# A change to a kernel

A Trainium2 kernel in raw Bass for eight cores. Each change is traced through the code before it is run; then its result is given, and at the end why.

## The inputs

From the reference program:

~~~python
D_MODEL = 1024
BATCH = 8
SEQ = 2048
DEPTH = 1
DEC_BATCH = 128
DEC_SEQ = 4
CONV_DIM = D_MODEL
CONV_WIDTH = 31
SSM_EXPAND = 2
SSM_DIM = SSM_EXPAND * D_MODEL
SSM_HEAD_DIM = 64
SSM_HEADS = SSM_DIM // SSM_HEAD_DIM
SSM_GROUPS = 8
SSM_STATE = 128
SSM_CONV_WIDTH = 4
SSM_CHUNK = 128
SSM_XBC = SSM_DIM + 2 * SSM_GROUPS * SSM_STATE
IN_SIZES = (CONV_DIM, CONV_DIM, CONV_DIM, SSM_DIM, SSM_XBC, SSM_HEADS, D_MODEL, D_MODEL)
IN_PROJ_DIM = 3 * CONV_DIM + SSM_DIM + SSM_XBC + SSM_HEADS + 2 * D_MODEL
EPS = 1e-6
def setup_inputs(seed: int = 0) -> dict:
    key = jax.random.key(seed)
    ks = jax.random.split(key, 26)
    f32 = jnp.float32
    def nrm(k, shape, s):
        return jax.random.normal(k, shape, f32) * s
    dt0 = jnp.exp(jax.random.uniform(ks[19], (DEPTH, SSM_HEADS), f32,
                                     minval=math.log(1e-3), maxval=math.log(1e-1)))
    return {
        'x_prompt': nrm(ks[0], (BATCH, SEQ, D_MODEL), 1.0),
        'x_sample': nrm(ks[1], (DEC_BATCH, DEC_SEQ, D_MODEL), 1.0),
        'c_prompt': nrm(ks[2], (BATCH, D_MODEL), 1.0),
        'c_sample': nrm(ks[3], (DEC_BATCH, D_MODEL), 1.0),
        'state_conf_conv': nrm(ks[4], (DEPTH, DEC_BATCH, CONV_WIDTH - 1, CONV_DIM), 1.0),
        'state_ssm_conv': nrm(ks[5], (DEPTH, DEC_BATCH, SSM_CONV_WIDTH - 1, SSM_XBC), 1.0),
        'state_ssm': nrm(ks[6], (DEPTH, DEC_BATCH, SSM_HEADS, SSM_HEAD_DIM, SSM_STATE), 0.1),
        'w_ada': nrm(ks[7], (DEPTH, D_MODEL, 3 * D_MODEL), 0.1 * D_MODEL ** -0.5),
        'b_ada': nrm(ks[8], (DEPTH, 3 * D_MODEL), 0.01),
        'g_pre': 1.0 + nrm(ks[9], (DEPTH, D_MODEL), 0.01),
        'g_post': 1.0 + nrm(ks[10], (DEPTH, D_MODEL), 0.01),
        'w_in': nrm(ks[11], (DEPTH, D_MODEL, IN_PROJ_DIM), D_MODEL ** -0.5),
        'conf_dw_w': nrm(ks[12], (DEPTH, CONV_WIDTH, CONV_DIM), CONV_WIDTH ** -0.5),
        'conf_dw_b': nrm(ks[13], (DEPTH, CONV_DIM), 0.01),
        'conf_ln_g': 1.0 + nrm(ks[14], (DEPTH, CONV_DIM), 0.01),
        'conf_ln_b': nrm(ks[15], (DEPTH, CONV_DIM), 0.01),
        'w_conf_out': nrm(ks[16], (DEPTH, CONV_DIM, D_MODEL), CONV_DIM ** -0.5),
        'ssm_dw_w': nrm(ks[17], (DEPTH, SSM_CONV_WIDTH, SSM_XBC), SSM_CONV_WIDTH ** -0.5),
        'ssm_dw_b': nrm(ks[18], (DEPTH, SSM_XBC), 0.01),
        'ssm_dt_bias': dt0 + jnp.log(-jnp.expm1(-dt0)),
        'ssm_a_log': jnp.log(jax.random.uniform(ks[20], (DEPTH, SSM_HEADS), f32, minval=1.0, maxval=16.0)),
        'ssm_d': 1.0 + nrm(ks[21], (DEPTH, SSM_HEADS), 0.01),
        'ssm_norm_g': 1.0 + nrm(ks[22], (DEPTH, SSM_DIM), 0.01),
        'w_ssm_out': nrm(ks[23], (DEPTH, SSM_DIM, D_MODEL), SSM_DIM ** -0.5),
        'w_o': nrm(ks[24], (DEPTH, D_MODEL, D_MODEL), D_MODEL ** -0.5),
    }
~~~

## The kernel

This version passes the check below. Parts that the changes do not touch are left out, as marked.

~~~python
import contextlib
import numpy as np
import concourse.bass as bass
import concourse.mybir as mybir
from concourse.bass_utils import run_bass_kernel_spmd
F32 = mybir.dt.float32
BF16 = mybir.dt.bfloat16
AF = mybir.ActivationFunctionType
ALU = mybir.AluOpType
D = 1024
NCORE = 8
SEQ = 2048
NT = SEQ + 64
# ... lines 14 to 17 left out
PC_CDW, PC_SDW, PC_GPRE, PC_GPOST, PC_BADA, PC_CDWB, PC_LNG, PC_LNB, PC_SDWB, PC_NG = (
# ... lines 19 to 24 left out
    def up(self, *key):
        self.n += self.step
        self.at[key] = self.n
        return self.sem, self.step
# ... lines 29 to 39 left out
def v3(ap, a):
    return ap.rearrange("p (a b) -> p a b", a=a)
def s16(ap):
    return ap.rearrange("p (a b) -> p a b", a=16)
# ... lines 44 to 47 left out
def blk(k):
    return slice(512 * k, 512 * k + 512) if k < NB else slice(SEQ, NT)
# ... lines 50 to 53 left out
def build_pass(known):
# ... lines 55 to 57 left out
    def tally(name, step=1):
        t = Tally(stack.enter_context(nc.semaphore(name)), step, None if known is None else known[name])
# ... lines 60 to 63 left out
    def din(name, shape):
        return nc.dram_tensor(name, list(shape), F32, kind="ExternalInput").ap()
    def dout(name, shape):
        return nc.dram_tensor(name, list(shape), F32, kind="ExternalOutput").ap()
# ... lines 68 to 74 stand in the diff
    w_wg = din("w_wg", [8, 128, 6144])
    w_c1 = din("w_c1", [8, 128, 2048])
    w_c2 = din("w_c2", [8, 128, 3072])
    w_wo = din("w_wo", [2, 128, 4096])
    st_conf = din("st_conf", [16, 30, D])
    st_cT = din("st_cT", [8, 128, 16, 30])
    st_xT = din("st_xT", [8, 128, 192])
    st_h = din("st_h", [16, 2048, 128])
    st_hT = din("st_hT", [8, 4, 128, 1024])
# ... lines 84 to 92 left out
    def sb(name, shape, dtype, place):
        n = 1
        for d_ in shape[1:]:
            n *= d_
        off = (place[0] + 31) // 32 * 32
        place[0] = off + n * (4 if dtype == F32 else 2)
        assert place[0] <= 229344, (name, place[0])
        return nc.alloc_sbuf_tensor_at(name, list(shape), dtype, offset=off)[:]
    ps = [stack.enter_context(nc.psum_tensor("ps%d" % i, [128, 512], F32))[:] for i in range(8)]
    def psb(i):
# ... lines 103 to 111 stand in the diff
    wdt = sb("wdt", [128, 8, 32], BF16, r0)
    epsb = sb("epsb", [128, 1], F32, r0)
    ssx = sb("ssx", [128, 3, 4], F32, r0)
    ssd = sb("ssd", [128, 4, 5], F32, r0)
    dts = sb("dts", [64, 6, 32], F32, r0)
    xtail = sb("xtail", [128, 8, 4, 3], F32, r0)
    yn_s = sb("yn_s", [128, 16, 64], BF16, r0)
    hT = sb("hT", [128, 8, NT], BF16, r0)
    v = sb("v", [128, 8, NT], BF16, r0)
    v0 = r0[0] - 8 * NT * 2
# ... lines 122 to 135 stand in the diff
    pa1 = [x0 + NT * 4]
# ... lines 137 to 146 stand in the diff
    a_up = pa[0]
    upad = [sb("upad%d" % i, [128, 30 + SEQ], BF16, pa) for i in range(2)]
    ups = [sb("ups%d" % i, [128, 16, 34], BF16, pa) for i in range(2)]
# ... lines 150 to 154 left out
    pb = [x0]
# ... lines 156 to 158 left out
    Dg = sb("Dg", [128, 4, 4, 128], BF16, pb)
    xdt = [sb("xdt%d" % i, [128, 4, 256], BF16, pb) for i in range(2)]
# ... lines 161 to 168 stand in the diff
    ytok = [sb("ytok%d" % i, [128, 4, 256], BF16, pb) for i in range(2)]
    HTbf = [sb("HTbf%d" % i, [128, 256], BF16, pb) for i in range(2)]
# ... lines 171 to 216 left out
    pe_done, act_done, dve_done, pool_done = tally("pe_done"), tally("act_done"), tally("dve_done"), tally("pool_done")
# ... lines 218 to 273 left out
    def bch(t, u, c, width):
        g, s = divmod(u, 4)
        return t[:, 4 * s + c, 4 * g:4 * g + 4].unsqueeze(2).broadcast_to([128, 4, width])
# ... lines 277 to 282 left out
    with nc.Block() as block:
        @block.tensor
        def _(e):
            SET = ((0, 1, 2), (5, 6, 7))
# ... lines 287 to 297 left out
            def pro(k):
                if k < NB:
# ... lines 300 to 305 left out
                    for q in range(4):
                        bank = (SET[k % 2] + (3 + k % 2,))[q]
# ... lines 308 to 318 left out
            def proj(m):
# ... lines 320 to 327 left out
                if m == 5:
                    e.wait_ge(*act_done["dend"])
                    e.wait_ge(*act_done["dend_s"])
# ... lines 331 to 336 left out
            def taps(m):
# ... lines 338 to 344 left out
                bank = ps[3 + m % 2]
                for tap in range(31):
                    if k < NB:
                        ins = e.matmul(bank, lhsT=Dc[cc % 2][:, tap, :], rhs=upad[cc % 2][:, 512 * k + tap:512 * k + tap + 512],
                                       start=(tap == 0), stop=(tap == 30))
                    else:
                        ins = e.matmul(s16(bank[:, 0:64]), lhsT=Dc[cc % 2][:, tap, :], rhs=ups[cc % 2][:, :, tap:tap + 4],
# ... lines 352 to 357 left out
            for m in range(40):
                if m + 1 < 5:
                    pro(m + 1)
                if m == 4:
# ... lines 362 to 367 left out
                                     start=(kc == 0), stop=(kc == 7))
                    for kc in range(8):
# ... lines 370 to 379 stand in the diff
                    proj(m + 1)
                if m != 4:
                    taps(m)
            for k in range(5):
                for cc in range(8):
# ... lines 385 to 387 left out
                    e.matmul(ps[5][:, 0:wid(k)], lhsT=onesb, rhs=ysq[cc % 2][:, 0, 0:wid(k)], start=(cc == 0), stop=(cc == 7))
                    e.matmul(ps[6][:, 0:wid(k)], lhsT=onesb, rhs=ysq[cc % 2][:, 1, 0:wid(k)], start=(cc == 0),
                             stop=(cc == 7)).then_inc(*pe_done.up("stat", k, cc))
            def item(k, u, j):
                g, s = divmod(u, 4)
                w = v3(wtile("wg", g), 8)
# ... lines 394 to 396 left out
                bank = ps[pp_bank(k, u, j)]
# ... lines 398 to 403 left out
                else:
                    c0_ = 128 * j + (512 if k == "z" else 0)
                    for kc in range(8):
                        ins = e.matmul(bank, lhsT=w[:, kc, c0_:c0_ + 128], rhs=hT[:, kc, blk(s)], start=(kc == 0), stop=(kc == 7))
                ins.then_inc(*pe_done.up(k, u, j))
            def btok(u):
# ... lines 410 to 412 left out
                for c in range(4):
                    ins = e.transpose(psb(4)[:, c * 128:(c + 1) * 128], xact[u % 2][:, 2, c * 128:(c + 1) * 128], identb)
# ... lines 415 to 421 left out
            def xtok(u):
                e.wait_ge(*dve_done["cbm", u])
                for c in range(4):
                    for j in range(2):
# ... lines 426 to 438 stand in the diff
                if n:
                    e.wait_ge(*dve_done["ytok", n - 1])
                for h in range(4):
                    e.matmul(ps[7][:, h * 64:(h + 1) * 64], lhsT=MT[c % 2][:, h, :], rhs=xdt[u % 2][:, c, h * 64:(h + 1) * 64],
# ... lines 443 to 451 left out
            def epi(u, part):
                if part == 0:
                    e.wait_ge(*pp_free("pyt", u, 0))
                    e.wait_ge(*dve_done["ytok", 4 * u + 3])
                    bank = v3(psb(pp_bank("pyt", u, 0)), 2)
                    for j in range(2):
                        for c in range(4):
                            ins = e.transpose(bank[:, j, c * 128:(c + 1) * 128], ytok[u % 2][:, c, j * 128:(j + 1) * 128], identb)
# ... lines 460 to 593 left out
        def _(e):
            SET = ((0, 1, 2), (5, 6, 7))
            e.wait_ge(*kf_in["kf"])
            e.activation(out=scT, in_=scT, func=AF.Silu).then_inc(*act_done.up("scT"))
            e.activation(out=a_bc, in_=a_bc, func=AF.Exp).then_inc(*act_done.up("a_bc"))
            e.wait_ge(*pool_done["ones"])
            def rms(k, np_):
                w = 4 if k < NB else 1
                e.wait_ge(*dve_done["ss", k])
                e.activation(out=ssx[0:np_, 1, 0:w], in_=ssx[0:np_, 0, 0:w], func=AF.Ln, bias=epsb[0:np_, :], scale=1.0 / D).then_inc(
                    *act_done.up("ln", k))
                e.wait_ge(*act_done["ln", k])
                e.activation(out=ssx[0:np_, 2, 0:w], in_=ssx[0:np_, 1, 0:w], func=AF.Exp, scale=-0.5).then_inc(*act_done.up("rs", k))
            def pro(k):
# ... lines 608 to 612 left out
                for q in range(4):
                    bank = (SET[k % 2] + (3 + k % 2,))[q]
                    e.wait_ge(*pe_done["xt", k, q])
                    for kc in (2 * q, 2 * q + 1):
                        ins = e.activation(out=hT[:, kc, blk(k)], in_=psb(bank)[:, (kc % 2) * 512:(kc % 2) * 512 + 512], func=AF.Identity,
                                           bias=modT[:, kc, 0:1], scale=G_all[:, kc, 0:1])
                ins.then_inc(*act_done.up("hT", k))
            def gates(m):
                cc, k = divmod(m, 5)
# ... lines 622 to 627 left out
            def conv_out(m):
                cc, k = divmod(m, 5)
                e.wait_ge(*pe_done["taps", m])
                e.activation(out=ycv[:, cc, blk(k)], in_=ps[3 + m % 2][:, 0:wid(k)], func=AF.Identity,
                             bias=prm[:, PC_CDWB + cc:PC_CDWB + cc + 1],
                             scale=0.5 if k < NB else 1.0).then_inc(*act_done.up("ycv", m))
            pro(0)
            gates(0)
            for m in range(40):
                if m + 1 < 5:
# ... lines 638 to 647 stand in the diff
                    e.activation(out=ecv, in_=v3(ps[5], 16), func=AF.Exp)
                    e.activation(out=cdv, in_=v3(ps[7], 16), func=AF.Exp)
                    e.activation(out=e_s, in_=ps[6][0:64, 32:64], func=AF.Exp).then_inc(*act_done.up("ec"))
                    e.wait_ge(*dve_done["dendd"])
                    e.activation(out=dendv, in_=dendv, func=AF.Exp).then_inc(*act_done.up("dend"))
                    e.activation(out=dend_s, in_=dend_s, func=AF.Exp).then_inc(*act_done.up("dend_s"))
# ... lines 654 to 666 left out
            def root(k):
                e.wait_ge(*dve_done["var", k])
                e.activation(out=mst[:, 1, 0:wid(k)], in_=mst[:, 1, 0:wid(k)], func=AF.Ln, bias=epsb).then_inc(*act_done.up("lnv", k))
                e.wait_ge(*act_done["lnv", k])
                e.activation(out=mst[:, 1, 0:wid(k)], in_=mst[:, 1, 0:wid(k)], func=AF.Exp, scale=-0.5).then_inc(*act_done.up("rstdv", k))
# ... lines 672 to 683 left out
            def item(k, u, j):
                g, s = divmod(u, 4)
                bank = ps[pp_bank(k, u, j)]
                e.wait_ge(*pe_done[k, u, j])
                if k == "p":
                    if s == 3:
                        e.activation(out=xtail[:, g, j, :], in_=bank[:, 509:512], func=AF.Copy)
                    if u >= 1:
                        e.wait_ge(*pool_done["hin", u - 1])
                    e.activation(out=xpad[u % 2][:, j, 3:515], in_=bank, func=AF.Copy).then_inc(*act_done.up("ev", "p", u, j))
                elif k == "c":
                    if u >= 2 and j < 2:
                        e.wait_ge(*dve_done["t1", u - 2])
                    col = PC_SDWB + CH(g, j)
                    e.activation(out=xact[u % 2][:, j, :], in_=bank, func=AF.Silu, bias=prm[:, col:col + 1]).then_inc(
                        *act_done.up("ev", "c", u, j))
                else:
                    if u >= 2:
                        e.wait_ge(*pool_done["yg", u - 2])
                    e.activation(out=zs[u % 2][:, j, :], in_=bank, func=AF.Silu).then_inc(*act_done.up("ev", "z", u, j))
            def decay(u, c):
                n = 4 * u + c
# ... lines 706 to 712 stand in the diff
                    e.wait_ge(*pe_done["py", n - 2])
                if u % 4 == 0 and c == 0:
# ... lines 715 to 718 left out
            def epi(u, part):
# ... lines 720 to 726 left out
                else:
# ... lines 728 to 730 left out
                    e.activation(out=rstd, in_=ps[pp_bank("pms", u, 0)], func=AF.Ln, bias=epsb, scale=1.0 / 256.0).then_inc(
                        *act_done.up("ev", "pms", u, 0))
                    e.wait_ge(*act_done["ev", "pms", u, 0])
                    e.activation(out=rstd, in_=rstd, func=AF.Exp, scale=-0.5).then_inc(*act_done.up("rstd", u))
            def step(g, k, i):
# ... lines 736 to 743 left out
                elif k == "c":
# ... lines 745 to 748 left out
                    for j in range(4):
                        col = PC_SDWB + CH(g, j)
                        ins = e.activation(out=xact_s[:, j, :], in_=ps[2][:, 64 * j:64 * j + 64], func=AF.Silu, bias=prm[:, col:col + 1])
                    ins.then_inc(*act_done.up("xact_s", g))
                elif k == "b2":
# ... lines 754 to 757 left out
                    e.activation(out=E_s.rearrange("p a b -> p (a b)"), in_=ps[2][0:64, 0:256], func=AF.Exp).then_inc(*act_done.up("E_s", g))
                    e.activation(out=cdc, in_=ps[2][:, 256:288], func=AF.Exp).then_inc(*act_done.up("cdc", g))
# ... lines 760 to 764 left out
                elif k == "ms":
# ... lines 766 to 768 left out
                    e.activation(out=rs_s, in_=ps[2][:, 0:64], func=AF.Ln, bias=epsb, scale=1.0 / 256.0).then_inc(*act_done.up("rsl", g))
                    e.wait_ge(*act_done["rsl", g])
                    e.activation(out=rs_s, in_=rs_s, func=AF.Exp, scale=-0.5).then_inc(*act_done.up("rs_s", g))
            for n in range(-1, 33):
                for s in range(8):
# ... lines 774 to 791 left out
                    if n + 1 < 32 and s == 5:
                        e.wait_ge(*pe_done["ptb", n + 1])
                        e.activation(out=Btok[(n + 1) % 2], in_=v3(psb(4)[:, 0:512], 4), func=AF.Copy).then_inc(*act_done.up("Btok", n + 1))
# ... lines 795 to 812 left out
            for i in range(17):
# ... lines 814 to 825 left out
                e.activation(out=ssd[0:np_, i % 4, 3:4], in_=ssd[0:np_, i % 4, 2:3], func=AF.Ln, bias=epsb[0:np_, :], scale=1.0 / D).then_inc(
                    *act_done.up("oln", i))
                e.wait_ge(*act_done["oln", i])
                e.activation(out=ssd[0:np_, i % 4, 4:5], in_=ssd[0:np_, i % 4, 3:4], func=AF.Exp, scale=-0.5).then_inc(*act_done.up("ors", i))
        @block.vector
        def _(e):
            SET = ((0, 1, 2), (5, 6, 7))
# ... lines 833 to 836 left out
            def pro(k):
# ... lines 838 to 850 left out
                else:
# ... lines 852 to 858 left out
                    e.tensor_tensor(out=g4(st4), in0=psb(0)[:, 0:512].rearrange("p (a b c) -> p a b c", a=8, b=16),
                                    in1=G_all[:, :, 1:17].unsqueeze(3).broadcast_to([128, 8, 16, 4]), op=ALU.mult).then_inc(*dve_done.up("st4"))
                    e.wait_ge(*dve_done["st4"])
                    e.tensor_tensor(out=g4(hT[:, :, SEQ:NT]), in0=g4(st4), in1=modT[:, 0:8, 1:17].unsqueeze(3).broadcast_to([128, 8, 16, 4]),
                                    op=ALU.add).then_inc(*dve_done.up("hTs"))
            def diag(cc):
# ... lines 865 to 867 left out
                e.tensor_tensor(out=Dc[cc % 2], in0=identb.unsqueeze(1).broadcast_to([128, 31, 128]),
                                in1=prm[:, c0_:c0_ + 241:8].unsqueeze(2).broadcast_to([128, 31, 128]), op=ALU.mult).then_inc(*dve_done.up("dc", cc))
            def glu(m):
# ... lines 871 to 882 left out
                else:
# ... lines 884 to 886 left out
                    ins = e.tensor_scalar(out=ups[cc % 2][:, :, 30:34], in0=s16(utail[:, cc, 30:94]), scalar1=0.5, scalar2=None, op0=ALU.mult)
# ... lines 888 to 892 left out
            e.tensor_tensor(out=modT[:, 0:16, :], in0=v3(ps[6][:, 0:272], 16), in1=prm[:, PC_BADA:PC_BADA + 16].unsqueeze(2).broadcast_to([128, 16, 17]),
                            op=ALU.add).then_inc(*dve_done.up("modT", 0))
            e.wait_ge(*dve_done["modT", 0])
            e.scalar_tensor_tensor(out=G_all, in0=modT[:, 8:16, :], scalar=1.0,
                                   in1=prm[:, PC_GPRE:PC_GPRE + 8].unsqueeze(2).broadcast_to([128, 8, 17]),
                                   op0=ALU.add, op1=ALU.mult).then_inc(*dve_done.up("G_all"))
            for m in range(40):
# ... lines 900 to 902 left out
                if m == 4:
                    e.wait_ge(*pe_done["ada", 11])
                    e.tensor_tensor(out=modT[:, 16:24, :], in0=v3(ps[7][:, 272:408], 8),
                                    in1=prm[:, PC_BADA + 16:PC_BADA + 24].unsqueeze(2).broadcast_to([128, 8, 17]), op=ALU.add).then_inc(
                        *dve_done.up("modT", 1))
                    e.wait_ge(*pe_done["dt"])
# ... lines 909 to 915 stand in the diff
                    e.scalar_tensor_tensor(out=dt_s, in0=dtm_s, scalar=0.0, in1=dt_s, op0=ALU.max, op1=ALU.add).then_inc(*dve_done.up("dt"))
# ... lines 917 to 931 stand in the diff
            e.tensor_scalar(out=utail, in0=utail, scalar1=0.5, scalar2=None, op0=ALU.mult).then_inc(*dve_done.up("utail"))
            def moments(k):
# ... lines 934 to 941 left out
                e.scalar_tensor_tensor(out=mst[:, 1, 0:w], in0=ps[6][:, 0:w], scalar=1.0 / D, in1=mst[:, 1, 0:w], op0=ALU.mult,
                                       op1=ALU.subtract).then_inc(*dve_done.up("var", k))
            def norm(k):
                w = wid(k)
                for cc in range(8):
                    e.tensor_tensor(out=ycv[:, cc, blk(k)], in0=ycv[:, cc, blk(k)], in1=mst[:, 0, 0:w], op=ALU.subtract).then_inc(
# ... lines 948 to 958 left out
            for k in range(5):
                moments(k)
                norm(k)
# ... lines 962 to 973 stand in the diff
                e.wait_ge(*dve_done["cbm", u])
                if n >= 2:
                    e.wait_ge(*pe_done["py", n - 2])
                e.tensor_tensor(out=MT[c % 2], in0=Et[c % 2], in1=cbm[:, c:c + 1, :].broadcast_to([128, 4, 128]), op=ALU.mult).then_inc(
                    *dve_done.up("MT", n))
            def back(u, c):
                n = 4 * u + c
                e.wait_ge(*pe_done["py", n])
                if n:
                    e.wait_ge(*dve_done["ytok", n - 1])
                e.tensor_tensor(out=hq(ytmp), in0=hq(ps[7][:, 256:512]), in1=bch(ecv, u, c, 64), op=ALU.mult).then_inc(*dve_done.up("ytmp", n))
# ... lines 985 to 987 left out
                e.tensor_tensor(out=HT[u // 4 % 2], in0=Hd, in1=ps[3][:, 0:256], op=ALU.add).then_inc(*dve_done.up("H", n))
# ... lines 989 to 991 left out
                e.tensor_tensor(out=ytok[u % 2][:, c, :], in0=ytmp, in1=ps[7][:, 0:256], op=ALU.add).then_inc(*dve_done.up("ytok", n))
            def skip(u):
# ... lines 994 to 997 left out
                pb_ = v3(psb(pp_bank("pyt", u, 0)), 2)
                for j in range(2):
                    ins = e.scalar_tensor_tensor(out=yg[:, j, :], in0=xact[u % 2][:, j, :], scalar=D_fm[:, 2 * g + j:2 * g + j + 1],
                                                 in1=pb_[:, j, :], op0=ALU.mult, op1=ALU.add)
                ins.then_inc(*dve_done.up("t1", u))
                dve_done.also("ev", "pyt", u, 0)
            def ynorm(u):
# ... lines 1005 to 1008 left out
                for j in range(2):
                    col = PC_NG + 2 * g + j
# ... lines 1011 to 1013 left out
            def step(g, k, i):
                b4 = lambda t, w: t[:, 4 * g:4 * g + 4].unsqueeze(2).broadcast_to([64, 4, w])
                if k == "x":
# ... lines 1017 to 1022 left out
                    e.tensor_tensor(out=hq(xdtd_s), in0=hq(xdt_s), in1=b4(dend_s, 64), op=ALU.mult).then_inc(*dve_done.up("xdtd_s", g))
                elif k == "b1":
# ... lines 1025 to 1030 left out
                    e.tensor_tensor(out=MT_s, in0=E_s, in1=cb_s.unsqueeze(1).broadcast_to([64, 4, 64]), op=ALU.mult).then_inc(*dve_done.up("MT_s", g))
# ... lines 1032 to 1036 left out
                elif k == "Y":
                    e.wait_ge(*pe_done["Y", "s", g, i])
                    if i:
                        e.wait_ge(*dve_done["ya", g, i - 1])
                        e.tensor_tensor(out=yts, in0=yts, in1=ps[2][0:64, 0:256], op=ALU.add).then_inc(*dve_done.up("ya", g, i))
# ... lines 1042 to 1045 left out
                    if i == 3:
# ... lines 1047 to 1050 left out
                        e.tensor_tensor(out=yk, in0=yts, in1=yacc, op=ALU.add).then_inc(*dve_done.up("yk", g))
                elif k == "S":
# ... lines 1053 to 1055 left out
                    e.tensor_tensor(out=h, in0=h, in1=ps[2], op=ALU.add).then_inc(*dve_done.up("S", g, i))
                elif k == "yt":
# ... lines 1058 to 1060 left out
                    for j in range(2):
                        ins = e.scalar_tensor_tensor(out=yg_s[:, j, :], in0=xact_s[:, j, :], scalar=D_fm[:, 2 * g + j:2 * g + j + 1],
                                                     in1=psb(2)[:, j * 64:j * 64 + 64], op0=ALU.mult, op1=ALU.add)
# ... lines 1064 to 1066 left out
                elif k == "ms":
                    e.wait_ge(*act_done["rs_s", g])
                    for j in range(2):
                        col = PC_NG + 2 * g + j
# ... lines 1071 to 1086 stand in the diff
                                back(n, 1)
                            mt(n, s)
                        if s in (1, 5, 7):
                            back(n, s // 2)
                    if s == 1 and n >= 1:
                        skip(n - 1)
# ... lines 1093 to 1100 stand in the diff
                                e.wait_ge(*dve_done["MT", 4 * n + 3])
                            e.tensor_tensor(out=cbm, in0=v3(ps[4], 4), in1=tri.unsqueeze(1).broadcast_to([128, 4, 128]), op=ALU.mult).then_inc(
                                *dve_done.up("cbm", n + 1))
                        if s == 7:
                            e.wait_ge(*pe_done["ptx", n + 1])
                            e.tensor_tensor(out=ahq(xdt[(n + 1) % 2]), in0=psb(4).rearrange("p (a h q) -> p a h q", a=4, h=4),
                                            in1=bcall(dtv, n + 1, 64), op=ALU.mult).then_inc(*dve_done.up("xdt", n + 1))
# ... lines 1108 to 1110 left out
            for m in range(80):
                dc, k = divmod(m % 40, 5)
                if m == 41:
                    e.wait_ge(*pe_done["mg", 39])
                    gp = prm[:, PC_GPOST:PC_GPOST + 8]
                    e.tensor_tensor(out=ggr, in0=modT[:, 16:24, 0:1].broadcast_to([128, 8, 128]), in1=gp.unsqueeze(2).broadcast_to([128, 8, 128]),
                                    op=ALU.mult)
                    e.tensor_tensor(out=g4(ggr_s), in0=modT[:, 16:24, 1:17].unsqueeze(3).broadcast_to([128, 8, 16, 4]),
                                    in1=gp.unsqueeze(2).unsqueeze(3).broadcast_to([128, 8, 16, 4]), op=ALU.mult).then_inc(*dve_done.up("ggr"))
# ... lines 1120 to 1123 left out
            for i in range(17):
# ... lines 1125 to 1127 left out
                e.tensor_tensor(out=s_[:, 2:3], in0=s_[:, 0:1], in1=s_[:, 1:2], op=ALU.add).then_inc(*dve_done.up("oss", i))
# ... lines 1129 to 1136 left out
        @block.gpsimd
        def _(e):
            e.dma_start(out=KB, in_=kb).then_inc(*kb_in.up("kb"))
# ... lines 1140 to 1146 stand in the diff
            e.memset(epsb, EPS).then_inc(*pool_done.up("ones"))
            for i in range(2):
# ... lines 1149 to 1164 left out
            def taps4(g):
                for j in (2, 3, 0, 1):
# ... lines 1167 to 1169 left out
                    e.tensor_tensor(out=Dg[:, j], in0=identb.unsqueeze(1).broadcast_to([128, 4, 128]),
                                    in1=prm[:, c0_:c0_ + 97:32].unsqueeze(2).broadcast_to([128, 4, 128]), op=ALU.mult).then_inc(
                        *pool_done.up("dg", g, j))
            def halo(u):
                if u >= 2:
                    e.wait_ge(*pe_done["c", u - 2, 1])
                if u % 4 == 0:
                    e.memset(xpad[u % 2][:, :, 0:3], 0.0).then_inc(*pool_done.up("hin", u))
# ... lines 1178 to 1189 stand in the diff
                    e.wait_ge(*pool_done["HT0", u // 4])
                if n:
                    e.wait_ge(*dve_done["H", n - 1])
                e.tensor_tensor(out=hq(Hd), in0=hq(HT[u // 4 % 2]), in1=bch(cdv, u, c, 64), op=ALU.mult).then_inc(*pool_done.up("Hd", n))
# ... lines 1194 to 1197 left out
            def masked_b(g, q):
# ... lines 1199 to 1201 left out
                e.tensor_tensor(out=Bm, in0=Bt_s.unsqueeze(1).broadcast_to([64, 4, 128]),
                                in1=seqm[:, 4 * q:4 * q + 4].unsqueeze(2).broadcast_to([64, 4, 128]), op=ALU.mult).then_inc(*pool_done.up("Bm", g, q))
                e.wait_ge(*h0f_in[q % 2][g, q])
                e.wait_ge(*act_done["cdc", g])
                for j in range(2):
                    h = h0f[q % 2][:, j]
                    ins = e.tensor_tensor(out=h, in0=h, in1=cdc[:, 16 * j + 4 * q:16 * j + 4 * q + 4].unsqueeze(2).broadcast_to([128, 4, 128]),
                                          op=ALU.mult)
                ins.then_inc(*pool_done.up("hsc", g, q))
            def sample(g, s, b):
                if (b, s) == (0, 0):
# ... lines 1213 to 1216 left out
                    e.tensor_copy(out=dtaB.rearrange("p j (h q) -> p (j h) q", h=2),
                                  in_=dta_s[:, 4 * g:4 * g + 4].unsqueeze(2).broadcast_to([64, 4, 64])).then_inc(*pool_done.up("R1_s", g))
# ... lines 1219 to 1225 left out
                elif (b, s) == (0, 7):
# ... lines 1227 to 1229 left out
                    e.tensor_tensor(out=Cm, in0=xact_s[:, 3, :].unsqueeze(1).broadcast_to([128, 16, 64]), in1=bmk, op=ALU.mult).then_inc(
# ... lines 1231 to 1245 left out
                    masked_b(g, 3)
                elif (b, s) == (3, 4) and g + 1 < 8:
# ... lines 1248 to 1254 stand in the diff
            e.dma_start(out=hist_s.rearrange("p a b c -> p (a b c)"), in_=st_xT[0]).then_inc(*hist_in.up(0))
            old(0, 0)
            old(0, 1)
            for n in range(-1, 33):
                for s in range(8):
# ... lines 1260 to 1268 stand in the diff
                            if g + 2 < 8:
                                fetch("wg", g + 2)
# ... lines 1271 to 1274 left out
                        if n % 4 == 3 and s == 6 and n < 31:
                            zero_state(n // 4 + 1)
# ... lines 1277 to 1284 stand in the diff
                                e.wait_ge(*pe_done["pst", 4 * n + 3])
                            e.tensor_tensor(out=ahq(xdtd), in0=ahq(xdt[(n + 1) % 2]), in1=bcall(dendv, n + 1, 64), op=ALU.mult).then_inc(
# ... lines 1287 to 1299 left out
            for dc in range(8):
                for k in range(5):
                    m = 40 + 5 * dc + k
                    e.wait_ge(*dve_done["mg", m])
                    e.tensor_tensor(out=merged[:, dc, blk(k)], in0=merged[:, dc, blk(k)], in1=sgc[m % 2][:, 0:wid(k)], op=ALU.add).then_inc(
# ... lines 1305 to 1310 left out
            for i in range(17):
# ... lines 1312 to 1314 left out
                e.tensor_tensor(out=ot[i % 4][0:np_, :], in0=ot[i % 4][0:np_, :], in1=xo[i % 4][0:np_, :], op=ALU.add).then_inc(
# ... lines 1316 to 1413 left out
def packed_constants(inp):
    i = np.arange(128)
    t = np.arange(64)
    same = t[:, None] // 4 == t[None, :] // 4
    kf = np.zeros((128, K_N), np.float32)
    kf[:, K_ID:K_ID + 128] = np.eye(128)
# ... lines 1420 to 1423 left out
    kf[:, K_PRM:K_PRM + 488] = np.concatenate(rows, axis=0).T
    kf[:, K_DTB:K_DTB + 32] = inp["ssm_dt_bias"][0]
    kf[:, K_A:K_A + 32] = inp["ssm_a_log"][0]
    kf[:, K_D:K_D + 16] = np.repeat(inp["ssm_d"][0].reshape(16, 2).T, 64, axis=0)
# ... lines 1428 to 1437 stand in the diff
    f = np.ascontiguousarray
    w = inp["w_in"][0]
    def piece(cols):
        return cols.reshape(-1, 128, cols.shape[1]).transpose(1, 0, 2)
    def flat(*tiles):
        return np.concatenate([piece(t).reshape(128, -1) for t in tiles], axis=1)
    def cols(off, i, n=128):
        return w[:, off + n * i:off + n * i + n]
    kf, kb = packed_constants(inp)
    shared = dict(kb=kb, w_dt=f(piece(w[:, OFF_DT:OFF_DT + 32])))
    shared["w_ada"] = f(np.stack([piece(inp["w_ada"][0][:, 256 * i:256 * i + 256]) for i in range(12)]))
    shared["w_wc"] = f(np.stack([flat(np.concatenate([cols(o, i) for o in (OFF_VAL, OFF_GLU, OFF_GATE)], axis=1)) for i in range(8)]))
    shared["w_wg"] = f(np.stack([flat(np.concatenate([cols(OFF_XS, i, 256), cols(OFF_B, i), cols(OFF_C, i), cols(OFF_Z, i, 256)], axis=1))
                                 for i in range(8)]))
    shared["w_c1"] = f(np.stack([flat(inp["w_conf_out"][0][:, 128 * i:128 * i + 128], cols(OFF_MC, i)) for i in range(8)]))
    shared["w_c2"] = f(np.stack([flat(inp["w_ssm_out"][0][:, 128 * i:128 * i + 128], cols(OFF_MS, i)) for i in range(8)]))
    shared["w_wo"] = f(np.stack([flat(inp["w_o"][0][:, 512 * i:512 * i + 512]) for i in range(2)]))
    maps = []
    for c in range(NCORE):
        s = slice(16 * c, 16 * c + 16)
# ... lines 1458 to 1502 left out
~~~

## The check

Each version is built for the chip and then run in the instruction-level simulator with its race detector on. The run must end, and the outputs must be finite and agree with the reference within bounds. A version can fail by a data race, a semaphore race, a deadlock, NaN or inf, wrong values, a read of memory that it has not written, or a refusal by the build. The simulator fills memory that was never written with NaN and refuses most reads of bytes that still belong to an earlier tile.

## Change 1, to the kernel above

~~~diff
--- before.py
+++ after.py
@@ -68,7 +68,7 @@
     xp = din("xp", [SEQ, D])
     xs_in = din("xs", [64, D])
     kf = din("kf", [128, K_N])
-    kb = din("kb", [128, 1280])
+    kb = din("kb", [128, 1408])
     w_dt = din("w_dt", [128, 8, 32])
     w_ada = din("w_ada", [12, 128, 8, 256])
     w_wc = din("w_wc", [8, 128, 3072])
@@ -103,9 +103,11 @@
         return ps[i].bitcast(BF16)
     r0 = [16512]
     KF = sb("KF", [128, K_N], F32, r0)
-    KB = sb("KB", [128, 1280], BF16, r0)
-    identb, sutb, bmk = KB[:, 0:128], KB[:, 128:256], s16(KB[:, 256:1280])
-    onesf = sb("onesf", [128, 128], F32, r0)
+    KB = sb("KB", [128, 1408], BF16, r0)
+    identb, trib, bmk = KB[:, 0:128], KB[:, 128:256], s16(KB[:, 256:1280])
+    negm = KB[:, 1280:1408]
+    dth = sb("dth", [128, 16, 32], BF16, r0)
+    dtl = sb("dtl", [128, 16, 32], BF16, r0)
     onesb = sb("onesb", [128, 128], BF16, r0)
     modT = sb("modT", [128, 24, 17], F32, r0)
     G_all = sb("G_all", [128, 8, 17], F32, r0)
@@ -122,14 +124,14 @@
     RB0 = r0[0]
     r0[0] += 24576
     c0 = r0[0]
-    dt_all = sb("dt_all", [128, 6, 16, 32], F32, r0)
+    dt_all = sb("dt_all", [128, 5, 16, 32], F32, r0)
     x0 = r0[0]
     identf, tri, sutf = KF[:, K_ID:K_ID + 128], KF[:, K_TRI:K_TRI + 128], KF[:, K_SUT:K_SUT + 128]
     prm = KF[:, K_PRM:K_PRM + 488]
     dtb_bc, a_bc, D_fm = KF[:, K_DTB:K_DTB + 32], KF[:, K_A:K_A + 32], KF[:, K_D:K_D + 16]
     scT = v3(KF[:, K_CT:K_CT + 136], 8)
     bdtri, samem, seqm = KF[0:64, K_BD:K_BD + 64], KF[0:64, K_SAME:K_SAME + 64], KF[0:64, K_SEQ:K_SEQ + 16]
-    dtv, dtav, ecv, cdv, dendv, dtalv = (dt_all[:, i] for i in range(6))
+    dtv, ecv, cdv, dendv, ncum = (dt_all[:, i] for i in range(5))
     dt_s, dta_s, e_s, dend_s, dtm_s, dtn_s = (dts[:, i] for i in range(6))
     pa = [x0]
     ycv = sb("ycv", [128, 8, NT], F32, pa)
@@ -137,10 +139,10 @@
     wa = [sb("wa%d" % i, [128, 8, 256], F32, pa1) for i in range(3)]
     xt = [sb("xt%d" % i, [128, 1024], F32, pa1) for i in range(4)]
     xn = sb("xn", [128, 4, 1024], BF16, pa1)
+    dtav = sb("dtav", [128, 16, 32], F32, list(pa1))
     xst = sb("xst", [64, 1024], F32, pa1)
     xns = sb("xns", [64, 1024], BF16, pa1)
     st4 = sb("st4", [128, 8, 64], F32, pa1)
-    dtab = sb("dtab", [128, 512], BF16, pa1)
     assert pa1[0] <= pa[0]
     pa2 = [RB0 + 12288]
     Dc = [sb("Dc0", [128, 31, 128], BF16, pa2), sb("Dc1", [128, 31, 128], BF16, pa)]
@@ -161,8 +163,6 @@
     xdtd = sb("xdtd", [128, 4, 256], BF16, pb)
     Btok = [sb("Btok%d" % i, [128, 4, 128], BF16, pb) for i in range(2)]
     cbm = sb("cbm", [128, 4, 128], F32, pb)
-    r1h = [sb("r1h%d" % i, [128, 4, 128], BF16, pb) for i in range(2)]
-    r1l = [sb("r1l%d" % i, [128, 4, 128], BF16, pb) for i in range(2)]
     Et = [sb("Et%d" % i, [128, 4, 128], F32, pb) for i in range(2)]
     MT = [sb("MT%d" % i, [128, 4, 128], BF16, pb) for i in range(2)]
     ytmp = sb("ytmp", [128, 256], F32, pb)
@@ -370,10 +370,11 @@
                         ins = e.matmul(ps[6][0:64, 0:32], lhsT=hT[:, kc, SEQ:NT], rhs=wdt[:, kc, :], start=(kc == 0), stop=(kc == 7))
                     ins.then_inc(*pe_done.up("dt"))
                     taps(4)
-                    e.wait_ge(*dve_done["dta"])
+                    e.wait_ge(*dve_done["dtl"])
                     e.wait_ge(*dve_done["modT", 1])
-                    e.matmul(ps[5], lhsT=tri, rhs=dtav.rearrange("p a b -> p (a b)"), start=True, stop=True)
-                    e.matmul(ps[7], lhsT=onesf, rhs=dtav.rearrange("p a b -> p (a b)"), start=True, stop=True)
+                    for bank, w in ((ps[5], trib), (ps[7], onesb)):
+                        e.matmul(bank, lhsT=w, rhs=dth.rearrange("p a b -> p (a b)"), start=True, stop=False)
+                        e.matmul(bank, lhsT=w, rhs=dtl.rearrange("p a b -> p (a b)"), start=False, stop=True)
                     e.matmul(ps[6][0:64, 32:64], lhsT=bdtri, rhs=dta_s, start=True, stop=True)
                     e.matmul(ps[6][0:64, 64:96], lhsT=samem, rhs=dta_s, start=True, stop=True).then_inc(*pe_done.up("cq"))
                 if m + 1 < 40:
@@ -426,13 +427,16 @@
                         ins = e.transpose(v3(psb(4), 4)[:, c, j * 128:(j + 1) * 128], xact[u % 2][:, j, c * 128:(c + 1) * 128], identb)
                 ins.then_inc(*pe_done.up("ptx", u))
             def seg(u, c):
-                e.wait_ge(*dve_done["r1h", u, c])
-                e.wait_ge(*pool_done["r1l", u, c])
+                g, s = divmod(u, 4)
                 if 4 * u + c >= 2:
                     e.wait_ge(*act_done["E", 4 * u + c - 2])
-                e.matmul(ps[5 + c % 2], lhsT=sutb, rhs=r1h[c % 2].rearrange("p a b -> p (a b)"), start=True, stop=False)
-                e.matmul(ps[5 + c % 2], lhsT=sutb, rhs=r1l[c % 2].rearrange("p a b -> p (a b)"), start=False,
-                         stop=True).then_inc(*pe_done.up("seg", 4 * u + c))
+                e.matmul(v3(ps[5 + c % 2], 4), lhsT=identb, rhs=negm.unsqueeze(1).broadcast_to([128, 4, 128]), start=True, stop=False)
+                for h in range(4):
+                    col = slice(4 * g + h, 4 * g + h + 1)
+                    for t in (dth, dtl):
+                        ins = e.matmul(ps[5 + c % 2][:, h * 128:(h + 1) * 128], lhsT=t[:, 4 * s + c, col].broadcast_to([128, 128]), rhs=trib,
+                                       start=False, stop=(h == 3 and t is dtl))
+                ins.then_inc(*pe_done.up("seg", 4 * u + c))
             def back(u, c):
                 n = 4 * u + c
                 e.wait_ge(*dve_done["MT", n])
@@ -638,10 +642,10 @@
                     pro(m + 1)
                 if m == 4:
                     e.wait_ge(*dve_done["dtabs"])
-                    e.activation(out=dtalv, in_=dtalv, func=AF.Exp)
+                    e.activation(out=ncum, in_=ncum, func=AF.Exp)
                     e.activation(out=dtn_s, in_=dtn_s, func=AF.Exp).then_inc(*act_done.up("dtx"))
                     e.wait_ge(*act_done["dtx"])
-                    e.activation(out=dtv, in_=dtalv, func=AF.Ln, bias=1.0)
+                    e.activation(out=dtv, in_=ncum, func=AF.Ln, bias=1.0)
                     e.activation(out=dt_s, in_=dtn_s, func=AF.Ln, bias=1.0).then_inc(*act_done.up("dtl"))
                     conv_out(4)
                     e.wait_ge(*pe_done["cq"])
@@ -706,7 +710,11 @@
                 e.wait_ge(*pe_done["seg", n])
                 if n >= 2:
                     e.wait_ge(*dve_done["MT", n - 2])
-                e.activation(out=Et[c % 2].rearrange("p a b -> p (a b)"), in_=ps[5 + c % 2], func=AF.Exp).then_inc(*act_done.up("E", n))
+                g, s = divmod(u, 4)
+                for h in range(4):
+                    ins = e.activation(out=Et[c % 2][:, h, :], in_=ps[5 + c % 2][:, h * 128:(h + 1) * 128], func=AF.Exp,
+                                       bias=ncum[:, 4 * s + c, 4 * g + h:4 * g + h + 1])
+                ins.then_inc(*act_done.up("E", n))
             def state(u, c):
                 n = 4 * u + c
                 if n >= 2:
@@ -909,7 +917,7 @@
                     e.tensor_tensor(out=dendv, in0=v3(ps[5], 16), in1=dtb_bc.unsqueeze(1).broadcast_to([128, 16, 32]), op=ALU.add)
                     e.tensor_tensor(out=dtm_s, in0=ps[6][0:64, 0:32], in1=dtb_bc[0:64, :], op=ALU.add).then_inc(*dve_done.up("dtp"))
                     e.wait_ge(*dve_done["dtp"])
-                    e.scalar_tensor_tensor(out=dtalv, in0=dendv, scalar=-1.0, in1=dendv, op0=ALU.mult, op1=ALU.min)
+                    e.scalar_tensor_tensor(out=ncum, in0=dendv, scalar=-1.0, in1=dendv, op0=ALU.mult, op1=ALU.min)
                     e.scalar_tensor_tensor(out=dtn_s, in0=dtm_s, scalar=-1.0, in1=dtm_s, op0=ALU.mult, op1=ALU.min).then_inc(*dve_done.up("dtabs"))
                     e.wait_ge(*act_done["dtl"])
                     e.scalar_tensor_tensor(out=dtv, in0=dendv, scalar=0.0, in1=dtv, op0=ALU.max, op1=ALU.add)
@@ -917,15 +925,16 @@
                     e.wait_ge(*dve_done["dt"])
                     e.tensor_tensor(out=dtav, in0=dtv, in1=a_bc.unsqueeze(1).broadcast_to([128, 16, 32]), op=ALU.mult)
                     e.tensor_tensor(out=dta_s, in0=dt_s, in1=a_bc[0:64, :], op=ALU.mult).then_inc(*dve_done.up("dta"))
+                    e.wait_ge(*dve_done["dta"])
+                    e.tensor_copy(out=dth, in_=dtav).then_inc(*dve_done.up("dth"))
+                    e.wait_ge(*dve_done["dth"])
+                    e.tensor_tensor(out=dtl, in0=dtav, in1=dth, op=ALU.subtract).then_inc(*dve_done.up("dtl"))
                     e.wait_ge(*act_done["ec"])
-                    e.wait_ge(*dve_done["dta"])
-                    e.tensor_copy(out=dendv, in_=v3(ps[5], 16))
-                    e.tensor_copy(out=dtm_s, in_=ps[6][0:64, 32:64])
-                    e.tensor_copy(out=dtab, in_=dtav.rearrange("p a b -> p (a b)")).then_inc(*dve_done.up("dtab"))
-                    e.wait_ge(*dve_done["dtab"])
-                    e.tensor_tensor(out=dendv, in0=v3(ps[7], 16), in1=dendv, op=ALU.subtract)
+                    e.tensor_scalar(out=ncum, in0=v3(ps[5], 16), scalar1=-1.0, scalar2=None, op0=ALU.mult)
+                    e.tensor_copy(out=dtm_s, in_=ps[6][0:64, 32:64]).then_inc(*dve_done.up("ncum"))
+                    e.wait_ge(*dve_done["ncum"])
+                    e.tensor_tensor(out=dendv, in0=v3(ps[7], 16), in1=ncum, op=ALU.add)
                     e.tensor_tensor(out=dend_s, in0=ps[6][0:64, 64:96], in1=dtm_s, op=ALU.subtract).then_inc(*dve_done.up("dendd"))
-                    e.tensor_tensor(out=dtalv, in0=dtav, in1=v3(dtab, 16), op=ALU.subtract).then_inc(*dve_done.up("dtal"))
                 if m % 5 == 2 and 1 <= m // 5 < 7:
                     diag(m // 5 + 1)
             e.wait_ge(*dve_done["u", 39])
@@ -962,12 +971,6 @@
                 if k:
                     gated(k - 1)
             gated(4)
-            def r1(u, c):
-                n = 4 * u + c
-                if n >= 2:
-                    e.wait_ge(*pe_done["seg", n - 2])
-                e.tensor_tensor(out=r1h[c % 2], in0=tri.unsqueeze(1).broadcast_to([128, 4, 128]), in1=bch(dtav, u, c, 128),
-                                op=ALU.mult).then_inc(*dve_done.up("r1h", u, c))
             def mt(u, c):
                 n = 4 * u + c
                 e.wait_ge(*act_done["E", n])
@@ -1071,16 +1074,13 @@
                         ins = e.scalar_tensor_tensor(out=yn_s[:, 2 * g + j, :], in0=yg_s[:, j, :], scalar=prm[:, col:col + 1], in1=rs_s,
                                                      op0=ALU.mult, op1=ALU.mult)
                     ins.then_inc(*dve_done.up("yn_s", g))
-            e.wait_ge(*dve_done["dtal"])
             e.wait_ge(*act_done["lns", 4, 7])
             e.wait_ge(*dve_done["vt", 4])
             for n in range(-1, 33):
                 for s in range(8):
                     if 0 <= n < 32:
                         if s == 0:
-                            r1(n, 2)
                             mt(n, 0)
-                            r1(n, 3)
                             mt(n, 1)
                         if s in (2, 3):
                             if s == 3:
@@ -1093,8 +1093,6 @@
                     if s == 5 and n >= 1:
                         ynorm(n - 1)
                     if n + 1 < 32:
-                        if s in (4, 5):
-                            r1(n + 1, s - 4)
                         if s == 6:
                             e.wait_ge(*pe_done["pcb", n + 1])
                             if n >= 0:
@@ -1140,7 +1138,6 @@
             e.dma_start(out=wdt, in_=w_dt).then_inc(*kb_in.up("wdt"))
             for i in range(2):
                 e.dma_start(out=wtile("wc", i), in_=w_wc[i]).then_inc(*w_in_[i].up("wc", i))
-            e.memset(onesf, 1.0)
             e.memset(onesb, 1.0)
             for i in range(2):
                 e.memset(upad[i][:, 0:30], 0.0)
@@ -1178,12 +1175,6 @@
                 else:
                     e.wait_ge(*act_done["ev", "p", u - 1, 1])
                     e.tensor_copy(out=xpad[u % 2][:, :, 0:3], in_=xpad[(u - 1) % 2][:, :, 512:515]).then_inc(*pool_done.up("hin", u))
-            def r1(u, c):
-                n = 4 * u + c
-                if n >= 2:
-                    e.wait_ge(*pe_done["seg", n - 2])
-                e.tensor_tensor(out=r1l[c % 2], in0=tri.unsqueeze(1).broadcast_to([128, 4, 128]), in1=bch(dtalv, u, c, 128),
-                                op=ALU.mult).then_inc(*pool_done.up("r1l", u, c))
             def decayed(u, c):
                 n = 4 * u + c
                 if u % 4 == 0 and c == 0:
@@ -1248,7 +1239,7 @@
                     old(g + 1, 0)
                     old(g + 1, 1)
             e.wait_ge(*dve_done["vt", 4])
-            e.wait_ge(*dve_done["dtal"])
+            e.wait_ge(*act_done["dend_s"])
             e.wait_ge(*utail_out["u"])
             zero_state(0)
             taps4(0)
@@ -1260,9 +1251,6 @@
                     if 0 <= n < 32:
                         if s % 2 == 0:
                             decayed(n, s // 2)
-                        if s == 0:
-                            r1(n, 2)
-                            r1(n, 3)
                         if n % 4 == 3 and s == 0:
                             g = n // 4
                             e.wait_ge(*pe_done["z", n, 1])
@@ -1277,8 +1265,6 @@
                     if n + 1 < 32:
                         if s == 0:
                             halo(n + 1)
-                        if s in (4, 5):
-                            r1(n + 1, s - 4)
                         if s == 7:
                             e.wait_ge(*dve_done["xdt", n + 1])
                             if n >= 0:
@@ -1428,10 +1414,11 @@
     kf[:64, K_BD:K_BD + 64] = same & (t[:, None] <= t[None, :])
     kf[:64, K_SAME:K_SAME + 64] = same
     kf[:64, K_SEQ:K_SEQ + 16] = t[:, None] // 4 == np.arange(16)[None, :]
-    kb = np.zeros((128, 1280), np.float32)
+    kb = np.zeros((128, 1408), np.float32)
     kb[:, 0:128] = np.eye(128)
-    kb[:, 128:256] = i[:, None] > i[None, :]
+    kb[:, 128:256] = i[:, None] <= i[None, :]
     kb[:, 256:1280] = (np.arange(16)[:, None] == t[None, :] // 4).reshape(1, 1024)
+    kb[:, 1280:1408] = -1e30 * (i[:, None] > i[None, :])
     return kf, kb
 def make_in_maps(inputs):
     inp = {n: np.asarray(a, dtype=np.float32) for n, a in inputs.items()}
~~~

### Trace

1. Hunks, in order.
- `kb` grows to 1408 columns. `trib` replaces `sutb` and `negm` is new. `dth` and `dtl` (bf16 [128,16,32]) join `r0`, and `onesf` goes.
- `dt_all` drops from six planes to five. `dtalv` becomes `ncum`. `dtav` moves to `list(pa1)`, so it shares bytes with `xst`. `dtab` goes.
- `r1h` and `r1l` leave `pb`.
- PE, m == 4: bf16 hi/lo pairs into ps5 and ps7 after dve "dtl".
- `seg`: a mask matmul plus eight broadcast-weight matmuls into ps5/ps6. Its waits on r1h and r1l go.
- ACT: scratch renamed; `decay` becomes four Exp instructions with bias `ncum`.
- DVE: the dt chain is rewritten; `r1` and the "dtal" waits go.
- Pool: `onesf` memset and `r1` go; the wait on "dtal" becomes act "dend_s".
- Host: `trib` is i<=j, and `negm` is -1e30 where i>j.

2. Space. In `r0`: KB +256, `onesf` -512, `dth` and `dtl` +2048, `dt_all` -2048, net -256 bytes. `pb` loses 4 x 1024 bytes. In `pa1`, relative to x0: start 8448, wa to 33024, xt to 49408, xn to 57600, xst to 61696, xns to 63744, st4 to 65792. `ycv` ends at 8*2112*4 = 67584, so `assert pa1[0] <= pa[0]` holds.

3. Does `dtav` destroy live data? `list(pa1)` copies the cursor, so `dtav` covers 57600..59648, the first half of `xst`. DVE writes it at m == 4 after `pe_done["dt"]`. That PE group reads `hT[:, :, SEQ:NT]`, the product of `st4`, of the transposes in ps0, and of the normalised samples that come from `xst`. Every step of that data chain needs `xst` already read, although the lines that read it are left out. The old contents are therefore finished with.

4. The same bytes also belong to `ycv`: cc 6 starts at 50688 and cc 7 at 59136. ACT writes cc 6 from m = 30 on, after `pe_done["taps", m]`. PE passed `dve_done["dtl"]` at m = 4, and the `dtl` subtract is the last printed read of `dtav`. The former later reader, `bch(dtav, ...)` in `r1`, is removed. The order is closed by that PE wait.

5. The chain at m == 4. DVE: `dt`, `dta`, wait "dta", copy to `dth`, wait "dth", subtract into `dtl`, up "dtl", then wait act "ec". PE waits "dtl", runs four bf16 and two fp32 matmuls, up "cq". ACT waits "cq", writes `ecv`, `cdv`, `e_s`, up "ec", then waits "dendd". DVE goes on to `ncum` and "dendd". Could this be a cycle? "dtl" comes before the wait on "ec", so none exists. "dtl" on `act_done` and on `dve_done` are keys of different tallies.

6. PSUM at m == 4. ps5 gets `trib` with `dth` (start) and then with `dtl` (stop); ps7 follows with `onesb`. Each bank holds one open group, and the next start targets another bank. The DVE read of ps5 for dt precedes "dtl", and the ps7 read of modT has its own wait. After "ec" DVE reads ps5 into `ncum` and ps7 into `dendv`, with ACT's reads done. `proj(5)` waits "dend" and "dend_s", which follow "dendd", so ps5, ps6 and ps7 have been read before they are reused.

7. Is `onesb` written before m = 4? Pool memsets it ahead of the `epsb` memset that carries "ones". ACT waits "ones" before `rms`, and PE reaches m = 4 only with hT from that path. `trib` and `negm` lie in KB, in the same DMA as `identb`.

8. `ncum` as scratch: DVE writes min(-x, x), ACT takes Exp in place and then Ln into `dtv`, up "dtl". The second DVE write follows "ec", which is later. `dendv` = ps7 + (-ps5), as before. ACT's later bias reads follow its own wait on "dendd", and DVE waited "ncum" before that. No later printed line writes `ncum`.

9. Values in `seg`. The mask gives out[m,n] = negm[m,n]. For m<=n that is a sum of zeros, since 0 * -1e30 is finite. With weights dth[k] repeated over 128 columns and rhs `trib`, each head adds sum over k<=n, that is cum[n]. ACT's bias adds -cum[m]. Et[m,n] = exp(cum[n]-cum[m]) for m<=n, and exp(about -1e30) = 0 elsewhere. The old form, `sutb` times `tri`*dta, gave the sum over m<k<=n, which agrees. Indices: u = 0, c = 0 reads row 0, columns 0..3; u = 5, c = 2 has g = 1, s = 1, row 6, columns 4..7; u = 31, c = 3 has row 15, columns 28..31. The bias uses the same ones.

10. Precision. hi plus lo keeps about 16 bits of each dta, and `ncum` comes from the same rounded terms in fp32. A cumulative sum of some hundreds then errs by thousandths at most. -1e30 fits bf16.

11. Accumulation in ps5/ps6. The Trainium skill's PSUM page says a first matmul with the start flag clears the bank's bits and later ones add where the bit is set. The mask matmul writes all 512 columns, so the eight slices add to it. Its output is 512 fp32, exactly one bank. The [128,1] slice widened with step 0 is one partition dim and one free dim; the TensorE page's column-step range for fast weight load includes 0.

12. Removed waits of `seg`. For 4u+c >= 2, `act_done["E", n-2]` frees the bank. For n = 0 and 1 nothing is waited for inside `seg`. ps5 and ps6 were last read by DVE in `moments(4)`, and r1h used to imply that DVE had passed it. What remains? The "c" items need Pool's `taps4(0)`, which stands after `dve_done["vt", 4]`, later than `moments(4)` in DVE order. If `seg(0, 0)` stands after those items on PE, the order holds. Its call site is left out. DVE formed r1(0, 0) at s = 4 of n = -1, and ACT's Btok copy, fed by the c items, stands at s = 5, which makes that placement likely but not shown.

13. The same edge serves `Et`, whose bytes in `pb` lie over the phase-A buffers: ACT writes after "seg", with PE behind Pool's "dg". Its reuse waits `dve_done["MT", n - 2]` before the first of four Exps, and only the fourth increments on the FIFO engine, so `mt` sees all heads. The other shifted `pb` buffers are first written by DVE after "lns" and "vt", or by Pool after "vt".

14. Pool's wait on "dend_s" covers `cdv` ("ec" is earlier on ACT) and `dendv` ("dend"). "dend_s" is posted at m = 4, so it cannot block. No remaining printed line waits on r1h, r1l, dtab or dtal.

15. Weighing. No certain fault was found. The riskiest new access is the first mask matmul into ps5/ps6 without a wait on DVE, closed by the "vt" to "dg" to "c" path provided the hidden order is as inferred; a data race there is the main alternative, and a refusal of the step-0 weights the next. The forecast is a pass.

Verdict before the run: it passes the check (chance of passing: 77 in 100).

### Result

The version passed the check. It also gave the right result on a Trainium2 chip.

## Why change 1 passed

A near version produced NaN or inf:

~~~text
NonfiniteError: dt.float32@ps5_set+256:[[512, 128], [1, 128]]_acted has 687 nonfinite elements, 4.193115234375%
~~~

From that version to this one:

~~~diff
--- before.py
+++ after.py
@@ -69,5 +69,5 @@
     xs_in = din("xs", [64, D])
     kf = din("kf", [128, K_N])
-    kb = din("kb", [128, 1280])
+    kb = din("kb", [128, 1408])
     w_dt = din("w_dt", [128, 8, 32])
     w_ada = din("w_ada", [12, 128, 8, 256])
@@ -104,6 +104,7 @@
     r0 = [16512]
     KF = sb("KF", [128, K_N], F32, r0)
-    KB = sb("KB", [128, 1280], BF16, r0)
+    KB = sb("KB", [128, 1408], BF16, r0)
     identb, trib, bmk = KB[:, 0:128], KB[:, 128:256], s16(KB[:, 256:1280])
+    negm = KB[:, 1280:1408]
     dth = sb("dth", [128, 16, 32], BF16, r0)
     dtl = sb("dtl", [128, 16, 32], BF16, r0)
@@ -430,9 +431,10 @@
                 if 4 * u + c >= 2:
                     e.wait_ge(*act_done["E", 4 * u + c - 2])
+                e.matmul(v3(ps[5 + c % 2], 4), lhsT=identb, rhs=negm.unsqueeze(1).broadcast_to([128, 4, 128]), start=True, stop=False)
                 for h in range(4):
                     col = slice(4 * g + h, 4 * g + h + 1)
                     for t in (dth, dtl):
                         ins = e.matmul(ps[5 + c % 2][:, h * 128:(h + 1) * 128], lhsT=t[:, 4 * s + c, col].broadcast_to([128, 128]), rhs=trib,
-                                       start=(t is dth), stop=(t is dtl))
+                                       start=False, stop=(h == 3 and t is dtl))
                 ins.then_inc(*pe_done.up("seg", 4 * u + c))
             def back(u, c):
@@ -976,6 +978,6 @@
                 if n >= 2:
                     e.wait_ge(*pe_done["py", n - 2])
-                e.scalar_tensor_tensor(out=MT[c % 2], in0=Et[c % 2], scalar=1.0, in1=cbm[:, c:c + 1, :].broadcast_to([128, 4, 128]),
-                                       op0=ALU.min, op1=ALU.mult).then_inc(*dve_done.up("MT", n))
+                e.tensor_tensor(out=MT[c % 2], in0=Et[c % 2], in1=cbm[:, c:c + 1, :].broadcast_to([128, 4, 128]), op=ALU.mult).then_inc(
+                    *dve_done.up("MT", n))
             def back(u, c):
                 n = 4 * u + c
@@ -1413,8 +1415,9 @@
     kf[:64, K_SAME:K_SAME + 64] = same
     kf[:64, K_SEQ:K_SEQ + 16] = t[:, None] // 4 == np.arange(16)[None, :]
-    kb = np.zeros((128, 1280), np.float32)
+    kb = np.zeros((128, 1408), np.float32)
     kb[:, 0:128] = np.eye(128)
     kb[:, 128:256] = i[:, None] <= i[None, :]
     kb[:, 256:1280] = (np.arange(16)[:, None] == t[None, :] // 4).reshape(1, 1024)
+    kb[:, 1280:1408] = -1e30 * (i[:, None] > i[None, :])
     return kf, kb
 def make_in_maps(inputs):
~~~

The place most likely to break is `Et`, now the exponential of cum[n]-cum[m], formed from a `ps` bank and the bias `ncum`. For m<=n this is a decay, at most 1. For m>n the sign turns, the exponent is a positive sum of up to 127 terms, and fp32 overflows near 88.7. The old form gave 0 there, from `sutb` against a product with `tri`, so its exponential was 1.

The line that holds it is `e.matmul(v3(ps[5 + c % 2], 4), lhsT=identb, rhs=negm...` with `start=True`. It puts -1e30 at i>j, the eight later matmuls add to it with `start=False`, and the Exp gives 0.

The near version lacked it: each head began with `start=(t is dth)` and nothing was masked before the Exp. Its message fits: `ps5_set+256` over [128, 128] is the slice h = 2 of ps5, and 687 of 16384 is 4.193 percent. `_acted` marks ScalarE's result as the nonfinite value.

That version's `op0=ALU.min` with 1.0 came after the Exp, so the checker stopped before the clamp could act. Whether the clamp would have given right values on a chip is not run. The rule that decides, a nonfinite result of a ScalarE activation fails, comes from the check and the message.

The trace in hindsight. The forecast was right. Step 9 decided it: it worked out the mask and got 0 for m>n, but never asked what the exponent would be without it, so overflow, the risk the near version met, stays unnamed. The final step ranks the mask matmul as a race risk instead. The last sentence of step 13 is not shown: it names only DVE and Pool as first writers of the other shifted `pb` buffers, while the lines that fill `HTbf` are left out and `state`, which waits on `py` two chunks back as a writer of a two-slot buffer would, stands in ACT's block. The recounted sums hold: -256 bytes in `r0`, 65792 against 67584, and `dtav` at 57600 to 59648. Step 12 rested on the left-out call site of `seg` and step 3 partly on left-out lines. The pass settles the race doubt on ps5/ps6 for the simulator's detector and shows that the build takes the step-0 weights; the right result on the chip supports both.

To carry over. When a segment sum is replaced by a difference of cumulative sums before an exponential, work out the exponent on the discarded side of the diagonal and check that it is masked before the Exp, since a clamp or a zero factor afterwards comes too late for a finiteness check.
